# Two-layer network of recurrent and mLSTM mixers with routed experts

A Trainium2 kernel in Tile, and a series of changes to it. Each change is traced through the code, then its result is given.

The kernel runs two layers over a residual stream `x` kept in SBUF: layer 0 mixes tokens with a gated linear recurrence, layer 1 with an mLSTM, and each ends in a mixture of 32 experts with two experts per token. `moe` walks the experts in 16 pairs; for each pair a one-hot table yields up to 64 token slots per expert, an indirect DMA gathers those rows from DRAM, TensorE runs gate, up and down products, and one-hot matmuls scatter the weighted result into `x`. Tokens beyond 64 per expert take a further window under `tc.If(m > CAP)`, and those beyond 128 take a dynamic loop. Expert weights stream through a ring of buffers, and the gather, the scatter of the previous pair and the matmuls of the current pair are interleaved through the `fill` steps of `gate_up`. The framework derives all semaphores from tile accesses, so slots, tags and the order of the conditional blocks decide what may overlap.

## The inputs

The reference program's inputs, by name, type and shape:

~~~text
x: float32 [1, 512, 1024]
c: float32 [1, 1024]
ctx: float32 [1, 256, 1024]
c_ctx: float32 [1024]
l0_ada_w: float32 [1024, 6144]
l0_ada_b: float32 [6144]
l0_norm1_g: float32 [1024]
l0_norm2_g: float32 [1024]
l0_rg_w_in: float32 [1024, 2560]
l0_rg_conv_w: float32 [4, 1280]
l0_rg_conv_b: float32 [1280]
l0_rg_w_a: float32 [2, 10, 128, 128]
l0_rg_b_a: float32 [2, 1280]
l0_rg_w_x: float32 [2, 10, 128, 128]
l0_rg_b_x: float32 [2, 1280]
l0_rg_lambda: float32 [2, 1280]
l0_rg_w_out: float32 [1280, 1024]
l0_moe_w_grp: float32 [1024, 4]
l0_moe_b_grp: float32 [4]
l0_moe_w_exp: float32 [1024, 32]
l0_moe_b_exp: float32 [32]
l0_moe_w_gate: float32 [32, 1024, 512]
l0_moe_w_up: float32 [32, 1024, 512]
l0_moe_w_down: float32 [32, 512, 1024]
l1_ada_w: float32 [1024, 6144]
l1_ada_b: float32 [6144]
l1_norm1_g: float32 [1024]
l1_norm2_g: float32 [1024]
l1_ml_w_in: float32 [1024, 3104]
l1_ml_b_gates: float32 [32]
l1_ml_norm_g: float32 [1024]
l1_ml_w_out: float32 [1024, 1024]
l1_moe_w_grp: float32 [1024, 4]
l1_moe_b_grp: float32 [4]
l1_moe_w_exp: float32 [1024, 32]
l1_moe_b_exp: float32 [32]
l1_moe_w_gate: float32 [32, 1024, 512]
l1_moe_w_up: float32 [32, 1024, 512]
l1_moe_w_down: float32 [32, 512, 1024]
final_norm_g: float32 [1024]
~~~

## The kernel

This version passes the check below. Parts that the changes do not touch are left out, as marked.

~~~python
from contextlib import ExitStack
import concourse.bass as bass
import concourse.tile as tile
from concourse import mybir
F32 = mybir.dt.float32
F32R = mybir.dt.float32r
BF = mybir.dt.bfloat16
I32 = mybir.dt.int32
AF = mybir.ActivationFunctionType
OP = mybir.AluOpType
AX = mybir.AxisListType
PSUM = bass.MemoryType.PSUM
ET = mybir.EngineType
P = 128
D = 1024
KD = D // P
SEQ = 512
CTX = 256
NTOK = SEQ + CTX
NT0 = NTOK // P
GRID_W = 64
ROWS = SEQ // GRID_W
EPS = 1e-6
DR = 1280
NB = DR // P
CONVW = 4
NE = 32
NG = 4
EG = 8
F = 512
CAP = 64
NPAIR = NE // 2
BIG = 1.0e30
class Net:
    def __init__(self, tc, A, out):
        self.tc, self.nc, self.A, self.out = tc, tc.nc, A, out
        nc = self.nc
        self.mod = nc.dram_tensor("mod_rows", (2, 4, 2, D), F32, kind="Internal").ap()
        self.hd = [nc.dram_tensor(f"h2_rows{l}", ((NT0 if l == 0 else 4) * P + 1, D), F32, kind="Internal").ap()
                   for l in range(2)]
    def consts(self, ctx):
        tc, nc = self.tc, self.nc
        cp = ctx.enter_context(tc.tile_pool(name="consts", bufs=1))
        self.cp = cp
        jp = cp.tile([P, P], F32, name="jp")
        nc.gpsimd.iota(jp, pattern=[[1, P]], base=0, channel_multiplier=-1, allow_small_or_imprecise_dtypes=True)
        self.ident = cp.tile([P, P], F32, name="ident")
        nc.vector.tensor_scalar(self.ident, jp, 0.0, None, op0=OP.is_equal)
        self.identb = cp.tile([P, P], BF, name="identb")
        nc.vector.tensor_scalar(self.identb, jp, 0.0, None, op0=OP.is_equal)
        self.before = cp.tile([P, P], BF, name="before")
        nc.vector.tensor_scalar(self.before, jp, 0.0, None, op0=OP.is_gt)
        self.onesb = cp.tile([P, P], BF, name="onesb")
        nc.vector.memset(self.onesb, 1.0)
        self.sel = cp.tile([P, 2], F32, name="sel")
        nc.vector.tensor_reduce(self.sel, self.ident.rearrange("p (j i) -> p i j", i=32)[:, 0:2, :], AX.X, OP.add)
        self.esel = cp.tile([12, 12, 32], F32, name="esel")
        nc.vector.memset(self.esel, 0.0)
        nc.vector.tensor_copy(self.esel[:, :, 0:2], self.ident[0:12, 0:12].unsqueeze(2).to_broadcast([12, 12, 2]))
        self.cT = cp.tile([P, KD, 32], F32, name="cT")
        nc.vector.memset(self.cT, 0.0)
        self.modT = cp.tile([P, 2, 2, KD, 2], F32, name="modT")
        self.iota64 = cp.tile([P, P], F32, name="iota64")
        nc.gpsimd.iota(self.iota64.rearrange("p (a b) -> p a b", a=2), pattern=[[0, 2], [1, 64]], base=0,
                       channel_multiplier=0, allow_small_or_imprecise_dtypes=True)
        self.iota1 = cp.tile([P, P], F32, name="iota1")
        nc.gpsimd.iota(self.iota1, pattern=[[1, P]], base=1, channel_multiplier=0,
                       allow_small_or_imprecise_dtypes=True)
        self.tile0 = cp.tile([P, NT0], F32, name="tile0")
        nc.gpsimd.iota(self.tile0, pattern=[[P, NT0]], base=0, channel_multiplier=0,
                       allow_small_or_imprecise_dtypes=True)
        self.pidx = cp.tile([P, 1], F32, name="pidx")
        nc.gpsimd.iota(self.pidx, pattern=[[0, 1]], base=0, channel_multiplier=1, allow_small_or_imprecise_dtypes=True)
        self.ada_b = cp.tile([12, 2, 512], F32, name="ada_b")
    def ada_cond(self):
# ... lines 76 to 78 left out
        with tc.tile_pool(name="cond", bufs=1) as p, tc.tile_pool(name="condp", bufs=1, space=PSUM) as pp:
            cr = p.tile([16, P], F32, name="cr")
            nc.sync.dma_start(cr[0:8, :], A["c"].rearrange("b (k d) -> (b k) d", d=P))
            nc.sync.dma_start(cr[8:16, :], A["c_ctx"].rearrange("(k d) -> k d", d=P))
            cs = p.tile([16, P], F32, name="cs")
            nc.scalar.activation(cs, cr, AF.Silu)
            pt = pp.tile([P, 16], F32, name="pt")
            nc.tensor.transpose(pt, cs, self.ident[0:16, 0:16])
            nc.vector.tensor_copy(self.cT[:, :, 0:2], pt.rearrange("p (i k) -> p k i", i=2))
    def ada_load(self, l, n, pool, tag="ws"):
        w = pool.tile([P, KD, 256], F32, name=tag)
        self.nc.sync.dma_start(w, self.A[f"l{l}_ada_w"][:, n * 256:(n + 1) * 256].rearrange("(k p) f -> p k f", p=P))
        return w
    def ada_mm(self, l, n, w, psum, work):
        nc, A = self.nc, self.A
        v, q = divmod(n, 4)
        ps = psum.tile([P, 512], F32, name="pg")
# ... lines 96 to 101 left out
        part = work.tile([P, 256], F32, name="part", bufs=1)
        nc.scalar.activation(part, ps[:, 0:256], AF.Copy)
        ps2 = psum.tile([P, 512], F32, name="pg")
# ... lines 105 to 114 left out
        else:
            nc.tensor.matmul(ps2[0:2, 0:256], self.sel, part, start=True, stop=True)
            row = work.tile([2, 256], F32, name="mrow", bufs=1)
            if v == 4:
                g2 = work.tile([2, 256], F32, name="g2row", bufs=1)
# ... lines 120 to 125 left out
    def mod_bcast(self, t, l, v, i):
        src = self.mod[l, v, i]
        self.nc.sync.dma_start(t, bass.AP(tensor=src.tensor, offset=src.offset, ap=[[0, P], [1, D]]))
    def rstd(self, ss, n, width):
        nc = self.nc
        nc.vector.tensor_scalar(ss[:, 0:n], ss[:, 0:n], 1.0 / width, EPS, op0=OP.mult, op1=OP.add)
        nc.scalar.activation(ss[:, 0:n], ss[:, 0:n], AF.Sqrt)
        nc.vector.reciprocal(ss[:, 0:n], ss[:, 0:n])
    def norm_T(self, l, xt, hhi, hlo, lat_perm, psum, work):
        nc = self.nc
        ss = work.tile([P, NT0], F32, name="ss")
        xn = work.tile([P, NT0, D], F32, name="xn")
# ... lines 138 to 142 left out
        for k in range(KD):
            pt = psum.tile([P, 2, 512], F32, name="pa")
# ... lines 145 to 147 left out
            hf = work.tile([P, NTOK], F32, name="hf", bufs=2)
# ... lines 149 to 158 left out
    def split(self, hi, lo, x, eng_lo):
        self.nc.scalar.activation(hi, x, AF.Copy)
        eng_lo.tensor_sub(lo, x, hi.bitcast(F32))
    def rg_small(self, l=0):
        tc, nc, A = self.tc, self.nc, self.A
        cp = self.cp
        svT = cp.tile([P, 126], F32, name="svT")
        self.g1T = [svT[:, 0:8], svT[:, 118:126]]
        with tc.tile_pool(name="sv", bufs=1) as p, tc.tile_pool(name="svp", bufs=1, space=PSUM) as pp:
            sv = p.tile([126, P], F32, name="sv")
# ... lines 169 to 175 left out
            pt = pp.tile([P, 126], F32, name="ptsv")
# ... lines 177 to 180 left out
            hb = cp.tile([P, 2, 2 * NB], F32, name="hb")
# ... lines 182 to 184 left out
            s = p.tile([P, 6, 20], F32, name="sps")
# ... lines 186 to 198 left out
            self.cl = cp.tile([P, 2, 20], F32, name="cl")
            nc.vector.tensor_scalar(self.cl[:, 0, :], s[:, 4, :], -4.0, None, op0=OP.mult)
            nc.vector.tensor_scalar(self.cl[:, 1, :], s[:, 4, :], -2.0, None, op0=OP.mult)
    def rg_mixer(self, ctx_y):
        tc, nc, A = self.tc, self.nc, self.A
        self.y = ctx_y.tile([P, NB, NTOK], F32, name="yrg")
        with ExitStack() as st:
            hp = st.enter_context(tc.tile_pool(name="h0", bufs=1))
            wsp = st.enter_context(tc.tile_pool(name="ws", bufs=3))
            hhi = hp.tile([P, KD, NTOK], F32R, name="hhi")
            hlo = hp.tile([P, KD, NTOK], F32R, name="hlo")
            pa = st.enter_context(tc.tile_pool(name="pa", bufs=2, space=PSUM))
            pb = st.enter_context(tc.tile_pool(name="pb", bufs=2, space=PSUM))
            with tc.tile_pool(name="n0", bufs=1) as wk:
                xt = wk.tile([P, NT0, D], F32, name="xt")
# ... lines 214 to 224 left out
            with tc.tile_pool(name="m0", bufs=2) as wk, tc.tile_pool(name="m1", bufs=1) as w1:
                def load(c0):
                    w = wsp.tile([P, KD, 256], F32, name="ws")
                    nc.sync.dma_start(w, A["l0_rg_w_in"][:, c0:c0 + 256].rearrange("(k p) f -> p k f", p=P))
                    return w
                def proj(wt, c):
                    hi = wk.tile([P, KD, P], F32R, name="whi")
                    lo = wk.tile([P, KD, P], F32R, name="wlo")
                    self.split(hi, lo, wt[:, :, c * P:(c + 1) * P], nc.gpsimd)
                    ps = pa.tile([P, 2, 512], F32, name="pa")
                    for k in range(KD):
                        for j, (w, h) in enumerate(((hi, hhi), (hi, hlo), (lo, hhi))):
                            a, z = (k == 0 and j == 0), (k == KD - 1 and j == 2)
                            nc.tensor.matmul(ps[:, 1, :], w[:, k, :], h[:, k, CTX:NTOK], start=a, stop=z)
                            nc.tensor.matmul(ps[:, 0, 256:512], w[:, k, :], h[:, k, 0:CTX], start=a, stop=z)
                    return ps.rearrange("p a b -> p (a b)")[:, 256:1024]
                uc = {}
                def stage_a(s, w):
                    for c in range(2):
                        b = 2 * s + c
                        ps = proj(w, c)
                        up = wk.tile([P, 773], F32, name="up")
# ... lines 247 to 251 left out
                        u = wk.tile([P, NTOK], F32, name="uc", bufs=4)
# ... lines 253 to 260 left out
                def stage_b(s, wg):
                    q4, a4, i4 = [], [], []
                    for c in range(2):
                        b = 2 * s + c
                        u = uc[b]
                        def gate(m):
                            ps = pb.tile([P, 1024], F32, name="pg")
                            nc.tensor.matmul(ps[:, 512:1024], wg[:, m, c, :], u[:, CTX:NTOK], start=True, stop=True)
                            nc.tensor.matmul(ps[:, 256:512], wg[:, m, c, :], u[:, 0:CTX], start=True, stop=True)
                            return ps[:, 256:1024]
                        for d in range(2):
                            v = d * NB + b
                            ps = gate(2 * d)
                            tr = wk.tile([P, NTOK], F32, name="tr")
                            nc.scalar.activation(tr, ps, AF.Tanh, scale=0.5, bias=self.ba[:, v:v + 1])
                            ps = gate(2 * d + 1)
                            ti = w1.tile([P, NTOK], F32, name=f"ti{2 * c + d}")
                            nc.scalar.activation(ti, ps, AF.Tanh, scale=0.5, bias=self.bx[:, v:v + 1])
                            q = w1.tile([P, NTOK], F32, name=f"q{2 * c + d}")
                            nc.scalar.activation(q, tr, AF.Exp, scale=self.cl[:, 0, v:v + 1],
                                                 bias=self.cl[:, 0, v:v + 1])
                            a = w1.tile([P, NTOK], F32, name=f"a{2 * c + d}")
# ... lines 283 to 304 left out
                def stage_c(s, w):
                    for c in range(2):
                        ps = proj(w, c)
                        g = wk.tile([P, NTOK], F32, name="gl", bufs=1)
                        nc.scalar.activation(g, ps, AF.Gelu_apprx_tanh)
                        nc.vector.tensor_mul(self.y[:, 2 * s + c, :], self.y[:, 2 * s + c, :], g)
                def load_gates(s):
                    wg = wk.tile([P, 4, 2, P], F32, name="wg")
                    for d in range(2):
                        for m, n in enumerate(("a", "x")):
                            nc.sync.dma_start(wg[:, 2 * d + m], A[f"l0_rg_w_{n}"][d, 2 * s:2 * s + 2]
                                              .rearrange("b i j -> i b j"))
                    return wg
                NS = NB // 2
# ... lines 319 to 335 left out
    def rg_out(self, x):
# ... lines 337 to 339 left out
        with tc.tile_pool(name="ro", bufs=1) as w1, tc.tile_pool(name="ro2", bufs=2) as wk, \
                tc.tile_pool(name="rop", bufs=4, space=PSUM) as pp:
            wo = w1.tile([P, NB, D], F32, name="wo")
# ... lines 343 to 345 left out
            gt = w1.tile([P, 2, D], F32, name="gt1")
            for i in range(2):
                self.mod_bcast(gt[:, i, :], 0, 0, i)
            for t in range(NT0):
                for h in range(2):
                    ps = pp.tile([P, 512], F32, name="po")
# ... lines 352 to 354 left out
                    tmp = wk.tile([P, 512], F32, name="tmp")
# ... lines 356 to 359 left out
    def moe_prep(self, l, x, NT, rt):
# ... lines 361 to 363 left out
        lg = rt.tile([P, NT, 36], F32, name="lg")
        with ExitStack() as st:
            w1 = st.enter_context(tc.tile_pool(name="mp1", bufs=1))
            wk = st.enter_context(tc.tile_pool(name="mp2", bufs=2))
            pp = st.enter_context(tc.tile_pool(name="mpp", bufs=2, space=PSUM))
            z = w1.tile([1, D], F32, name="zrow")
            nc.vector.memset(z, 0.0)
            nc.sync.dma_start(hd[0:1, :], z)
            wr = w1.tile([P, KD, 36], F32, name="wr")
            nc.sync.dma_start(wr[:, :, 0:NG], A[f"l{l}_moe_w_grp"].rearrange("(k p) g -> p k g", p=P))
            nc.sync.dma_start(wr[:, :, NG:36], A[f"l{l}_moe_w_exp"].rearrange("(k p) g -> p k g", p=P))
            rb = w1.tile([P, 36], F32, name="rb")
# ... lines 376 to 379 left out
            g2 = w1.tile([P, len(conds), D], F32, name="g2b")
            sh = w1.tile([P, len(conds), D], F32, name="sh2b")
# ... lines 382 to 384 left out
            for t in range(NT):
                i = 1 if l == 0 and t < 2 else 0
                xs = x[:, off + t, :]
                h = wk.tile([P, D], F32, name="h2")
                ss = wk.tile([P, 1], F32, name="ss2")
# ... lines 390 to 394 left out
                hT = wk.tile([P, KD, P], F32, name="h2T")
                for a in range(2):
                    pt = pp.tile([P, 4, P], F32, name="pt")
# ... lines 398 to 400 left out
                pl = pp.tile([P, 36], F32, name="pl")
# ... lines 402 to 404 left out
            def bc(a, *shape):
                return a.to_broadcast([P, NT] + list(shape))
            V = nc.vector
            gl = lg[:, :, 0:NG]
            el = lg[:, :, NG:36]
            m = w1.tile([P, NT, 1], F32, name="m")
            V.tensor_reduce(m.rearrange("p t o -> p (t o)"), gl, AX.X, OP.max)
            eg = w1.tile([P, NT, NG], F32, name="eg")
            V.tensor_sub(eg, gl, bc(m, NG))
            nc.scalar.activation(eg, eg, AF.Exp)
            psel = w1.tile([P, NT, 1], F32, name="psel")
            V.tensor_reduce(psel.rearrange("p t o -> p (t o)"), eg, AX.X, OP.add)
            V.reciprocal(psel, psel)
            pos = w1.tile([P, NE], F32, name="pos")
            nc.gpsimd.iota(pos, pattern=[[1, NE]], base=0, channel_multiplier=0,
                           allow_small_or_imprecise_dtypes=True)
            def first(vals, n, oh, mx, tag):
                V.tensor_reduce(mx.rearrange("p t o -> p (t o)"), vals, AX.X, OP.max)
                V.tensor_tensor(oh, vals, bc(mx, n), OP.is_lt)
                pn = pos[:, 0:n].unsqueeze(1).to_broadcast([P, NT, n])
                V.scalar_tensor_tensor(oh, oh, 64.0, pn, op0=OP.mult, op1=OP.add)
                mi = w1.tile([P, NT, 1], F32, name="mi" + tag)
                V.tensor_reduce(mi.rearrange("p t o -> p (t o)"), oh, AX.X, OP.min)
                V.tensor_tensor(oh, pn, bc(mi, n), OP.is_equal)
            og = w1.tile([P, NT, NG], F32, name="og")
            first(gl, NG, og, m, "g")
            V.tensor_scalar(og, og, 1.0, BIG, op0=OP.subtract, op1=OP.mult)
            e1 = w1.tile([P, NT, NE], F32, name="e1")
            V.tensor_add(e1.rearrange("p t (g e) -> p t g e", e=EG), el.rearrange("p t (g e) -> p t g e", e=EG),
                         og.unsqueeze(3).to_broadcast([P, NT, NG, EG]))
            m1 = w1.tile([P, NT, 1], F32, name="m1")
            o1 = w1.tile([P, NT, NE], F32, name="o1")
            first(e1, NE, o1, m1, "a")
            V.scalar_tensor_tensor(e1, o1, -BIG, e1, op0=OP.mult, op1=OP.add)
            m2 = w1.tile([P, NT, 1], F32, name="m2")
            o2 = w1.tile([P, NT, NE], F32, name="o2")
# ... lines 441 to 447 left out
            wt = w1.tile([P, NT, NE], F32, name="wt")
# ... lines 449 to 451 left out
            asg = w1.tile([P, NT, NE], BF, name="asg")
            V.tensor_add(asg, o1, o2)
            cum = w1.tile([P, NT, NE], BF, name="cum")
# ... lines 455 to 457 left out
            tot = w1.tile([P, NE], BF, name="tot")
            V.tensor_add(tot, cum[:, NT - 1, :], asg[:, NT - 1, :])
            pr = pp.tile([P, NT, NE], F32, name="pt")
            nc.tensor.matmul(pr, self.before, asg, start=True, stop=False)
            nc.tensor.matmul(pr, self.onesb, cum, start=False, stop=True)
            pc = pp.tile([P, NE], F32, name="pl")
            nc.tensor.matmul(pc, self.onesb, tot, start=True, stop=True)
            self.cnt = rt.tile([1, NE + NPAIR], I32, name="cnt")
            V.tensor_copy(self.cnt[:, 0:NE], pc[0:1, :])
            V.tensor_reduce(self.cnt[:, NE:], pc[0:1, :].rearrange("p (a b) -> p a b", b=2), AX.X, OP.max)
            self.rk = rt.tile([P, NE, NT], F32, name="rk")
# ... lines 469 to 471 left out
            self.tb = rt.tile([P, NT, 2], BF, name="tb")
# ... lines 473 to 475 left out
            self.wp = rt.tile([P, NT, NE, 3], BF, name="wp")
# ... lines 477 to 480 left out
    def moe(self, l, x, NT, wring, nring):
# ... lines 482 to 484 left out
        V = nc.vector
        with ExitStack() as st:
            rt = st.enter_context(tc.tile_pool(name="rt", bufs=1))
            pieces = {}
            def piece(name, e, h):
                w = wring.tile([P, 4, F], F32, name="wring")
                if name == "down":
                    w = w.rearrange("p a b -> p (a b)").rearrange("p (j d) -> p j d", j=2)
                    src = A[f"l{l}_moe_w_down"][e, h * 256:(h + 1) * 256, :].rearrange("(p j) d -> p j d", j=2)
                else:
                    src = A[f"l{l}_moe_w_{name}"][e, h * 512:(h + 1) * 512, :].rearrange("(p j) f -> p j f", j=4)
                nc.sync.dma_start(w, src)
                pieces[name, e, h] = w
# ... lines 498 to 507 left out
            wk = st.enter_context(tc.tile_pool(name="mw", bufs=2))
            w1 = st.enter_context(tc.tile_pool(name="mw1", bufs=1))
            pgu = st.enter_context(tc.tile_pool(name="pgu", bufs=1, space=PSUM))
            pdn = st.enter_context(tc.tile_pool(name="pdn", bufs=2, space=PSUM))
            ptr = st.enter_context(tc.tile_pool(name="ptr", bufs=2, space=PSUM))
            psc = st.enter_context(tc.tile_pool(name="psc", bufs=2, space=PSUM))
            conds = (0, 1) if l == 0 else (0,)
            gt = w1.tile([P, len(conds), D], F32, name="gt2b")
# ... lines 516 to 518 left out
            def table(p, off):
                oh = wk.tile([P, NT, 2, CAP], BF, name="oh")
                rk = self.rk[:, 2 * p:2 * p + 2, :]
                if off is not None:
                    r2 = w1.tile([P, 2, NT], F32, name="rkoff")
                    V.tensor_scalar(r2, rk, off, None, op0=OP.subtract)
                    rk = r2
                V.tensor_tensor(oh, self.iota64[:, 0:CAP].unsqueeze(1).unsqueeze(1).to_broadcast([P, NT, 2, CAP]),
                                rk.rearrange("p e t -> p t e").unsqueeze(3).to_broadcast([P, NT, 2, CAP]), OP.is_equal)
                return oh
            def slots(p, oh, r, idx):
                ps = ptr.tile([P, 8], F32, name="tr")
# ... lines 531 to 536 left out
                s = w1.tile([P, 8], F32, name="slot")
                nc.scalar.activation(s, ps, AF.Copy)
                V.tensor_add(r[:, 0:1], s[:, 0:1], s[:, 1:2])
                V.tensor_copy(idx, r[:, 0:1])
                for lo, hi, c in ((0, CAP, 2), (CAP, P, 5)):
                    V.tensor_add(s[lo:hi, 0:1], s[lo:hi, c:c + 1], s[lo:hi, c + 1:c + 2])
                    V.tensor_add(r[lo:hi, 1:2], s[lo:hi, 0:1], s[lo:hi, c + 2:c + 3])
# ... lines 544 to 546 left out
            def onehot(oht, r):
                rt_ = w1.tile([P, NT], F32, name="rt_")
                V.tensor_scalar(rt_, self.tile0[:, 0:NT], r, -1.0, op0=OP.subtract, op1=OP.mult)
                V.tensor_tensor(oht.rearrange("p (t n) -> p t n", n=P),
                                self.iota1.unsqueeze(1).to_broadcast([P, NT, P]),
                                rt_.unsqueeze(2).to_broadcast([P, NT, P]), OP.is_equal)
            def gather(idx, xg):
                nc.gpsimd.indirect_dma_start(out=xg, out_offset=None, in_=hd,
                                             in_offset=bass.IndirectOffsetOnAxis(ap=idx[:, 0:1], axis=0))
            def tokens_T(xg, xT):
                for h in range(2):
                    pt = ptr.tile([P, 4, P], F32, name="tr")
                    for j in range(4):
                        nc.tensor.transpose(pt[:, j, :], xg[:, h * 512 + j:h * 512 + 512:4], self.ident)
                    nc.scalar.activation(xT[:, 4 * h:4 * h + 4, :], pt, AF.Copy)
            def scatter_tile(t, h, lhsT, ys):
                ps = psc.tile([P, 512], F32, name="ps")
                for i, y in enumerate(ys):
                    nc.tensor.matmul(ps, lhsT, y, start=i == 0, stop=i == len(ys) - 1)
                xs = x[:, off + t, h * 512:(h + 1) * 512]
                V.tensor_add(xs, xs, ps)
            def weigh(yh, yl, parts, eng):
                y = wk.tile([P, 512], F32, name="yw")
                for k, ps, r, g in parts:
                    V.scalar_tensor_tensor(y[k], ps, r[:, 1:2], g[:, 0, :], op0=OP.mult, op1=OP.mult)
                if l == 0:
                    y2 = w1.tile([P, 512], F32, name="yw2")
                    for k, ps, r, g in parts:
                        V.scalar_tensor_tensor(y2[k], ps, r[:, 2:3], g[:, 1, :], op0=OP.mult, op1=OP.mult)
                    V.tensor_add(y, y, y2)
                nc.scalar.activation(yh, y, AF.Copy)
                eng.tensor_sub(yl, y, yh.bitcast(F32))
            def gate_up(p, xT, fill):
                e = (2 * p, 2 * p + 1)
                step = 0
                pg = pgu.tile([P, F], F32, name="pg")
                pu = pgu.tile([P, F], F32, name="pu")
                for h in range(2):
                    for n, ps in (("gate", pg), ("up", pu)):
                        for j in range(4):
                            for i in range(2):
                                nc.tensor.matmul(ps[64 * i:64 * i + 64, :], xT[:, 4 * h + j, 64 * i:64 * i + 64],
                                                 pieces[n, e[i], h][:, j, :], start=h == 0 and j == 0,
                                                 stop=h == 1 and j == 3)
                            for f in fill.pop(step, ()):
                                f()
                            step += 1
                s = w1.tile([P, F], F32, name="sg")
                nc.scalar.activation(s, pg, AF.Silu)
                V.tensor_mul(s, s, pu)
                return s
            def hidden_T(s):
                hT = w1.tile([P, 4, P], F32, name="hT")
                pt = ptr.tile([P, 4, P], F32, name="tr")
                for h in range(2):
                    for j in range(2):
                        nc.tensor.transpose(pt[:, 2 * h + j, :], s[:, 256 * h + j:256 * h + 256:2], self.ident)
                    nc.scalar.activation(hT[:, 2 * h:2 * h + 2, :], pt[:, 2 * h:2 * h + 2, :], AF.Copy)
                return hT
            def down(p, hT, c, yh, yl, r):
                pd = pdn.tile([P, 512], F32, name="pd")
                for h in range(2):
                    for j in range(2):
                        for i in range(2):
                            nc.tensor.matmul(pd[64 * i:64 * i + 64, :], hT[:, 2 * h + j, 64 * i:64 * i + 64],
                                             pieces["down", 2 * p + i, h][:, j, c * 512:(c + 1) * 512],
                                             start=h == 0 and j == 0, stop=h == 1 and j == 1)
                weigh(yh[:, c, :], yl[:, c, :], ((slice(0, P), pd, r, gt[:, :, c * 512:(c + 1) * 512]),), nc.gpsimd)
            dup = w1.tile([P, 2, 2, CAP], F32, name="dup")
            for c in range(2):
                V.tensor_copy(dup[:, :, c, :], self.ident.rearrange("p (i s) -> p i s", i=2))
            xgm = w1.tile([P, D], F32, name="xgm")
            xTm = w1.tile([P, KD, P], F32, name="xTm")
            sm = w1.tile([P, 2, 256], F32, name="sm")
            hm = w1.tile([P, 2, 2, P], F32, name="hm")
            rd = w1.tile([P, 2, 4], F32, name="rd")
            rmt = w1.tile([P, 2, 4], F32, name="rmt")
            rm = [rmt[:, 0, :], rmt[:, 1, :]]
            rl = w1.tile([P, 4], F32, name="rl")
            idm = w1.tile([P, 1], I32, name="idm")
            idl = w1.tile([P, 1], I32, name="idl")
            yh2 = w1.tile([P, 2, 512], F32R, name="yh2")
            yl2 = w1.tile([P, 2, 512], F32R, name="yl2")
            nw = 3 if l == 0 else 2
            def more_up(p, i, r):
                ps = psc.tile([P, 512], F32, name="ps")
                nc.tensor.matmul(ps[:, 0:nw], dup[:, i].rearrange("p a b -> p (a b)"), r[:, 0:nw], start=True, stop=True)
                V.tensor_copy(rd[:, i, 0:nw], ps[:, 0:nw])
                ps = psc.tile([P, 512], F32, name="ps")
                for c, n in enumerate(("gate", "up")):
                    for h in range(2):
                        for j in range(4):
                            for a in range(2):
                                nc.tensor.matmul(ps[64 * a:64 * a + 64, 256 * c:256 * c + 256],
                                                 xTm[:, 4 * h + j, 64 * i:64 * i + 64],
                                                 pieces[n, 2 * p + i, h][:, j, 256 * a:256 * a + 256],
                                                 start=h == 0 and j == 0, stop=h == 1 and j == 3)
                nc.scalar.activation(sm[:, i, :], ps[:, 0:256], AF.Silu)
                V.tensor_mul(sm[:, i, :], sm[:, i, :], ps[:, 256:512])
            def more_down(p, i):
                pt = ptr.tile([P, 4, P], F32, name="tr")
                for j in range(2):
                    nc.tensor.transpose(pt[:, j, :], sm[:, i, j:256:2], self.ident)
                nc.scalar.activation(hm[:, i], pt[:, 0:2, :], AF.Copy)
                pd = pdn.tile([P, 512], F32, name="pd")
                for h in range(2):
                    for j in range(2):
                        for a in range(2):
                            nc.tensor.matmul(pd[64 * a:64 * a + 64, :], hm[:, i, j, 64 * h:64 * h + 64],
                                             pieces["down", 2 * p + i, h][:, j, a * 512:(a + 1) * 512],
                                             start=h == 0 and j == 0, stop=h == 1 and j == 1)
                ks = [slice(64 * c, 64 * c + 64) for c in range(2)]
                weigh(yh2[:, i, :], yl2[:, i, :],
                      [(k, pd[k], rd[k, i, :], gt[k, :, c * 512:(c + 1) * 512]) for c, k in enumerate(ks)], V)
            def more_scatter(i):
                oht = w1.tile([P, NT * P], F32R, name="oht2")
                onehot(oht, rd[:, i, 0:1])
                for t in range(NT):
                    for c in range(2):
                        k = slice(64 * c, 64 * c + 64)
                        scatter_tile(t, c, oht[k, t * P:(t + 1) * P], (yh2[k, i, :], yl2[k, i, :]))
            def more_prep(p, r, idx, off, xg):
                slots(p, table(p, off), r, idx)
                gather(idx, xg)
            roff = w1.tile([P, 1], F32, name="roff")
            rr, xgs = {}, {}
            order = order[::-1]
            def load(n):
                for _ in range(n):
                    if order:
                        piece(*order.pop())
            def cnt(p):
                return nc.values_load(self.cnt[0:1, NE + p:NE + p + 1], min_val=0, max_val=NT * P)
            def each(p, f, *a):
                for i in range(2):
                    n = nc.values_load(self.cnt[0:1, 2 * p + i:2 * p + i + 1], min_val=0, max_val=NT * P)
                    with tc.If(n > CAP):
                        f(p, i, *a) if f is not more_scatter else f(i)
            def prepare(p):
                rr[p] = wk.tile([P, 4], F32, name="slotr", bufs=4)
                idx = wk.tile([P, 1], I32, name="idx")
                oh = table(p, None)
                def step():
                    slots(p, oh, rr[p], idx)
                    xgs[p] = w1.tile([P, D], F32, name="xg")
                    gather(idx, xgs[p])
                return step
            def further(p, m):
                with tc.If(m > CAP):
                    more_prep(p, rm[p % 2], idm, float(CAP), xgm)
            def scatter_more(p, m):
                with tc.If(m > CAP):
                    each(p, more_scatter)
            load(nring)
            prepare(0)()
            xT = w1.tile([P, KD, P], F32, name="xT")
            tokens_T(xgs[0], xT)
            prepare(1)()
            m = cnt(0)
            further(0, m)
            nxt = prepare(2)
            todo = []
            for p in range(NPAIR):
                fill = {}
                if nxt:
                    fill[4 if p else 0] = [nxt]
                for i, f in enumerate(todo):
                    fill.setdefault(16 - len(todo) + i, []).append(f)
                if p > 0:
                    fill.setdefault(3, []).append(lambda: scatter_more(p - 1, m0))
                s = gate_up(p, xT, fill)
                if p + 1 < NPAIR:
                    xT = w1.tile([P, KD, P], F32, name="xT")
                    tokens_T(xgs[p + 1], xT)
                with tc.If(m > CAP):
                    with tc.If(m > 2 * CAP):
                        V.memset(roff, 2.0 * CAP)
                        with tc.For_i(2 * CAP, m, CAP) as o:
                            xg = w1.tile([P, D], F32, name="xgl")
                            more_prep(p, rl, idl, roff, xg)
                            tokens_T(xg, xTm)
                            for i in range(2):
                                n = nc.values_load(self.cnt[0:1, 2 * p + i:2 * p + i + 1], min_val=0, max_val=NT * P)
                                with tc.If(n > o):
                                    more_up(p, i, rl)
                                    more_down(p, i)
                                    more_scatter(i)
                            V.tensor_scalar(roff, roff, float(CAP), None, op0=OP.add)
                    tokens_T(xgm, xTm)
                    each(p, more_up, rm[p % 2])
                load(8)
                hT = hidden_T(s)
                oht = w1.tile([P, NT * P], F32R, name="oht")
                onehot(oht, rr[p][:, 0:1])
                nxt = prepare(p + 3) if p + 3 < NPAIR else None
                m0 = m
                if p + 1 < NPAIR:
                    m = cnt(p + 1)
                    further(p + 1, m)
                with tc.If(m0 > CAP):
                    each(p, more_down)
                yh = w1.tile([P, 2, 512], F32R, name="yh")
                yl = w1.tile([P, 2, 512], F32R, name="yl")
                down(p, hT, 0, yh, yl, rr[p])
                down(p, hT, 1, yh, yl, rr[p])
                load(4)
                todo = [lambda t=t, c=c, oht=oht, yh=yh, yl=yl: scatter_tile(t, c, oht[:, t * P:(t + 1) * P],
                                                                             (yh[:, c, :], yl[:, c, :]))
                        for c in range(2) for t in range(NT)]
            scatter_more(NPAIR - 1, m0)
            for f in todo:
                f()
    def ml_in(self, x, sp):
        tc, nc, A = self.tc, self.nc, self.A
        V = nc.vector
        W = A["l1_ml_w_in"]
        self.qT = sp.tile([P, 4, SEQ], F32, name="qT")
        self.kT = sp.tile([P, 4, SEQ], F32, name="kT")
        self.kt = sp.tile([P, NT0, 512], F32, name="kt")
        self.v1 = sp.tile([P, NT0, 8, 129], F32, name="v1")
        self.og = sp.tile([P, 4, D], F32, name="og")
        self.li = sp.tile([64, NTOK], F32, name="li")
        self.lf = sp.tile([64, NTOK], F32, name="lf")
        nc.gpsimd.memset(self.v1[:, :, :, 128:129], 1.0)
        with ExitStack() as st:
            hp = st.enter_context(tc.tile_pool(name="h1", bufs=1))
            wsp = st.enter_context(tc.tile_pool(name="ws1", bufs=2))
            hhi = hp.tile([P, KD, NTOK], F32R, name="hhi")
            hlo = hp.tile([P, KD, NTOK], F32R, name="hlo")
            pa = st.enter_context(tc.tile_pool(name="pa1", bufs=2, space=PSUM))
            pb = st.enter_context(tc.tile_pool(name="pb1", bufs=2, space=PSUM))
            with tc.tile_pool(name="n1", bufs=1) as wk:
                self.norm_T(1, x, hhi, hlo, True, pa, wk)
            with tc.tile_pool(name="i1", bufs=2) as wk, tc.tile_pool(name="i2", bufs=1) as w1:
                ng = w1.tile([P, D], F32, name="ng")
                g = A["l1_ml_norm_g"]
                nc.sync.dma_start(ng, bass.AP(tensor=g.tensor, offset=g.offset, ap=[[0, P], [1, D]]))
                def load(c0, n):
                    w = wsp.tile([P, KD, n], F32, name="ws")
                    nc.sync.dma_start(w, W[:, c0:c0 + n].rearrange("(k p) f -> p k f", p=P))
                    return w
                def split(w, n=256):
                    parts = []
                    for a in range(2):
                        hi = wk.tile([P, 4, n], F32R, name="whi", bufs=3)
                        lo = wk.tile([P, 4, n], F32R, name="wlo", bufs=3)
                        self.split(hi, lo, w[:, 4 * a:4 * a + 4, :], nc.gpsimd)
                        parts.append((hi, lo))
                    return parts
                def chan(ps, parts, c, t0, t1):
                    for k in range(KD):
                        hi, lo = parts[k // 4]
                        for j, (w, h) in enumerate(((hi, hhi), (hi, hlo), (lo, hhi))):
                            nc.tensor.matmul(ps, w[:, k % 4, c * P:(c + 1) * P], h[:, k, t0:t1],
                                             start=k == 0 and j == 0, stop=k == KD - 1 and j == 2)
                def toks(ps, parts, t):
                    for k in range(KD):
                        hi, lo = parts[k // 4]
                        for j, (w, h) in enumerate(((hi, hhi), (hi, hlo), (lo, hhi))):
                            nc.tensor.matmul(ps, h[:, k, t * P:(t + 1) * P], w[:, k % 4, :],
                                             start=k == 0 and j == 0, stop=k == KD - 1 and j == 2)
                wg0 = w1.tile([P, KD, 32], F32, name="wg0")
                nc.sync.dma_start(wg0, W[:, 3072:3104].rearrange("(k p) f -> p k f", p=P))
                bg = w1.tile([P, 1], F32, name="bg")
# ... lines 811 to 814 left out
                wgp = wsp.tile([P, KD, 4, 32], F32, name="ws")
# ... lines 816 to 818 left out
                ps = pa.tile([P, 2, 512], F32, name="pa")
# ... lines 820 to 826 left out
                for i in range(12):
                    parts = split(load(256 * i, 256))
                    if i < 4:
                        for c in range(2):
                            blk = 2 * (i % 2) + c
                            ps = pa.tile([P, 512], F32, name="pa")
# ... lines 833 to 837 left out
                        if i >= 2:
                            for t in range(2):
                                ps = pa.tile([P, 512], F32, name="pa")
                                toks(ps[:, 0:256], parts, t)
                                nc.scalar.activation(self.kt[:, t, 256 * (i - 2):256 * (i - 1)], ps[:, 0:256], AF.Copy)
                    elif i < 8:
                        for t in range(NT0):
                            ps = pa.tile([P, 512], F32, name="pa")
# ... lines 846 to 849 left out
                    else:
                        for t in range(4):
                            ps = pa.tile([P, 512], F32, name="pa")
# ... lines 853 to 858 left out
    def ml_att(self, st, yT):
        tc, nc = self.tc, self.nc
        V = nc.vector
        w1 = st.enter_context(tc.tile_pool(name="at1", bufs=1))
        rows = tc.tile_pool(name="rows", bufs=1)
        rw = rows.__enter__()
        ppo = st.enter_context(tc.tile_pool(name="ato", bufs=2, space=PSUM))
        ppw = st.enter_context(tc.tile_pool(name="atw", bufs=2, space=PSUM))
        pps = st.enter_context(tc.tile_pool(name="ats", bufs=2, space=PSUM))
        dirs = ((0, 32), (32, 64))
        li, lf = self.li, self.lf
        ab = rw.tile([64, NTOK], F32, name="ab")
# ... lines 871 to 875 left out
        ones = rw.tile([64, CTX], F32, name="ones")
        V.memset(ones, 1.0)
        m = rw.tile([64, NTOK], F32, name="mrow1")
        fc = rw.tile([64, NTOK], F32, name="fc")
# ... lines 880 to 889 left out
        r, g = li, w1.tile([64, NTOK], F32, name="grow")
        V.tensor_sub(r, li, fc)
        V.tensor_sub(g, fc, m)
        win = rw.tile([64, SEQ], F32, name="win")
        wst = rw.tile([64, NTOK], F32, name="wst")
        V.memset(wst, 0.0)
        emn = rw.tile([64, SEQ], F32, name="emn")
# ... lines 897 to 905 left out
        rT = w1.tile([P, 4, 64], F32, name="rT")
        eT = w1.tile([P, 4, 64], F32, name="eT")
        sT = w1.tile([P, NT0, 64], F32, name="sT")
        for src, dst, o, n in ((wst, sT, 0, NT0), (r, rT, CTX, 4), (emn, eT, 0, 4)):
            pt = ppw.tile([P, 512], F32, name="pw")
# ... lines 911 to 913 left out
        for t in range(4):
            pt = ppw.tile([P, 512], F32, name="pw")
# ... lines 916 to 918 left out
        qw = w1.tile([P, 2, 4, SEQ], F32, name="qw")
        selh = rw.tile([64, 2, 8, 64], F32, name="selh")
        for d, (a, z) in enumerate(dirs):
            V.tensor_copy(selh[:, d], self.ident[0:64, a:a + 8].unsqueeze(2).to_broadcast([64, 8, 64]))
        dec = w1.tile([P, 2, 4, 4], F32, name="dec")
        for d, (a, z) in enumerate(dirs):
            for b in range(4):
                pw = ppw.tile([P, 512], F32, name="pw")
# ... lines 927 to 932 left out
        wk = st.enter_context(tc.tile_pool(name="at2", bufs=2))
        C = w1.tile([P, 2, 4, 4, 129], F32, name="C")
        for d in range(2):
            seq = [(0, 1)] + ([(2,), (3,), (4,)] if d == 0 else [(5,), (4,), (3,)])
            for i, ts in enumerate(seq):
                pc = ppo.tile([P, 2, 512], F32, name="po")
                kws = []
                for t in ts:
                    kw = wk.tile([P, 8, 64], F32, name="kw", bufs=3)
# ... lines 942 to 959 left out
        mask = w1.tile([P, 2, P], BF, name="mask")
        jp = w1.tile([P, P], F32, name="jp2")
# ... lines 962 to 964 left out
        hs = w1.tile([P, 4, 8, P], F32, name="hs")
        for h in range(8):
            b, q0 = h // 2, 64 * (h % 2)
            ps = pps.tile([P, 512], F32, name="ps")
# ... lines 969 to 972 left out
            for d in range(2):
                row = 32 * d + h
                pw = ppw.tile([P, 512], F32, name="pw")
# ... lines 976 to 979 left out
                w = wk.tile([P, 4, P], F32, name=f"w{d}")
# ... lines 981 to 984 left out
            for cp in range(2):
                po = ppo.tile([P, 2, 512], F32, name="po")
# ... lines 987 to 993 left out
                den = wk.tile([P, 2, 2], F32, name="den")
# ... lines 995 to 1003 left out
        for c in range(4):
            sq = wk.tile([P, 8, P], F32, name="sq", bufs=1)
            nc.scalar.activation(sq, hs[:, c], AF.Square)
            ss = wk.tile([P, 8], F32, name="ssh")
# ... lines 1008 to 1011 left out
            for a in range(2):
                pt = ppw.tile([P, 4, P], F32, name="pw")
# ... lines 1014 to 1018 left out
    def ml_out(self, x, yT):
        tc, nc, A = self.tc, self.nc, self.A
        with tc.tile_pool(name="mo", bufs=1) as w1, tc.tile_pool(name="mo2", bufs=2) as wk, \
                tc.tile_pool(name="mop", bufs=4, space=PSUM) as pp:
            wo = w1.tile([P, KD, D], F32, name="wo1")
# ... lines 1024 to 1026 left out
            gt = w1.tile([P, D], F32, name="gt11")
            self.mod_bcast(gt, 1, 0, 0)
            for t in range(4):
                for h in range(2):
                    ps = pp.tile([P, 512], F32, name="po1")
# ... lines 1032 to 1034 left out
                    tmp = wk.tile([P, 512], F32, name="tmp1")
# ... lines 1036 to 1038 left out
    def final(self, x):
        tc, nc, A = self.tc, self.nc, self.A
        with tc.tile_pool(name="fin", bufs=2) as wk, tc.tile_pool(name="fin1", bufs=1) as w1:
            fg = w1.tile([P, D], F32, name="fg")
            g = A["final_norm_g"]
            nc.sync.dma_start(fg, bass.AP(tensor=g.tensor, offset=g.offset, ap=[[0, P], [1, D]]))
            for t in range(4):
                xs = x[:, 2 + t, :]
                y = wk.tile([P, D], F32, name="yf")
                ss = wk.tile([P, 1], F32, name="ssf")
                nc.scalar.activation(y, xs, AF.Square, accum_out=ss)
                self.rstd(ss, 1, D)
                nc.vector.scalar_tensor_tensor(y, xs, ss, fg, op0=OP.mult, op1=OP.mult)
                nc.sync.dma_start(self.out[0, t * P:(t + 1) * P, :], y)
def body(tc, A, out, upto=None, dbg=None):
    nc = tc.nc
    with ExitStack() as ctx:
# ... lines 1056 to 1059 left out
        ypool = tc.tile_pool(name="ypool", bufs=1, side="right")
        yp = ypool.__enter__()
        n.rg_mixer(yp)
        xp = ctx.enter_context(tc.tile_pool(name="xp", bufs=1))
        x = xp.tile([P, NT0, D], F32, name="xres")
# ... lines 1065 to 1069 left out
        with tc.tile_pool(name="wring", bufs=12) as wring:
            n.moe(0, x, NT0, wring, 12)
        if upto == "moe0":
            nc.sync.dma_start(dbg["x"].rearrange("(t p) d -> p t d", p=P), x)
            return
        lat = lambda a: a.rearrange("(t p) d -> p t d", p=P)
        sp = tc.tile_pool(name="store", bufs=1, side="right")
        store = sp.__enter__()
        n.ml_in(x, store)
        with tc.tile_pool(name="yTp", bufs=1) as yTp:
            yT = yTp.tile([P, KD, SEQ], F32, name="yT")
            with ExitStack() as st:
                n.ml_att(st, yT)
            n.ml_out(x, yT)
# ... lines 1084 to 1087 left out
        with tc.tile_pool(name="wring2", bufs=13) as wring:
            n.moe(1, x, 4, wring, 13)
# ... lines 1090 to 1092 left out
_INS = ["x", "c", "ctx", "c_ctx"]
for _l, _m in ((0, ["rg_w_in", "rg_conv_w", "rg_conv_b", "rg_w_a", "rg_b_a", "rg_w_x", "rg_b_x", "rg_lambda",
                    "rg_w_out"]),
               (1, ["ml_w_in", "ml_b_gates", "ml_norm_g", "ml_w_out"])):
    _INS += [f"l{_l}_{_n}" for _n in ["ada_w", "ada_b", "norm1_g", "norm2_g"] + _m +
             ["moe_w_grp", "moe_b_grp", "moe_w_exp", "moe_b_exp", "moe_w_gate", "moe_w_up", "moe_w_down"]]
_INS.append("final_norm_g")
def kernel(**inputs):
    import numpy as np
    import concourse.bacc as bacc
    from concourse.bass_utils import run_bass_kernel_spmd
    nc = bacc.Bacc("TRN2", target_bir_lowering=False, num_devices=1)
    arrays, A = {}, {}
    for name in _INS:
        a = np.ascontiguousarray(inputs[name])
        arrays[f"in_{name}_dram"] = a
        A[name] = nc.dram_tensor(f"in_{name}_dram", a.shape, mybir.dt.from_np(a.dtype), kind="ExternalInput").ap()
    out = nc.dram_tensor("out_0_dram", (1, SEQ, D), F32, kind="ExternalOutput").ap()
    with tile.TileContext(nc) as tc:
        body(tc, A, out)
    r = run_bass_kernel_spmd(nc, [arrays], core_ids=[0])
    return r.results[0]["out_0_dram"]
~~~

## The check

Each version is built for the chip and then run in the instruction-level simulator with its race detector on. The run must end, and the outputs must be finite and agree with the reference within bounds. A version can fail by a data race (a PSUM bank conflict among them), a semaphore race, a deadlock, NaN or inf, wrong values, a read of memory that it has not written, or a refusal by the build. The simulator fills memory that was never written with NaN and refuses most reads of bytes that still belong to an earlier tile. Tile gives a tile its slot at its first write; tiles of one tag take their slots in the order in which the code first writes them, while other ready work may be reordered; a deadlock over slots is found when the kernel is built.

## Change 1, to the kernel above

~~~diff
--- before.py
+++ after.py
@@ -748,6 +748,8 @@
                 yh = w1.tile([P, 2, 512], F32R, name="yh")
                 yl = w1.tile([P, 2, 512], F32R, name="yl")
                 down(p, hT, 0, yh, yl, rr[p])
+                with tc.If(m0 > CAP):
+                    each(p, more_scatter)
                 down(p, hT, 1, yh, yl, rr[p])
                 load(4)
                 todo = [lambda t=t, c=c, oht=oht, yh=yh, yl=yl: scatter_tile(t, c, oht[:, t * P:(t + 1) * P],
~~~

The change adds, between the two `down` calls of each pair, a block under `m0 > CAP` that calls `more_scatter` through `each`, and leaves the existing `scatter_more` calls in place. Two things are to be checked: whether each expert's rows in `yh2` and `yl2` are added to `x` exactly once, and whether `yh`, `yl` and `oht` keep their contents across the new block until their last reader.

`scatter_more(p - 1, m0)` at step 3 of `gate_up` covers pairs 0 to 14, and `scatter_more(NPAIR - 1, m0)` after the loop covers pair 15. At each of these calls `m0` is the count of the pair being scattered. The added block calls `more_scatter` for pair p in iteration p, after `more_down`. The next writers of `rd`, `yh2` and `yl2` are `more_up` and `more_down` of iteration p + 1, which stand behind that iteration's `gate_up`. Both scatters of a pair therefore read the same rows and the same token numbers, and `V.tensor_add(xs, xs, ps)` accumulates.

The new block writes `oht2`, `rt_`, `ps` and `x`. `oht`, `yh` and `yl` have tags of their own and stay intact until the `todo` entries read them.

Layer 0 spreads 2 × 768 = 1536 assignments over 32 experts, 48 on average, so an expert more than a third above the mean passes `CAP` = 64. For each such expert the tokens of rank 64 to 127 receive their contribution twice, and the residual stream is wrong.

Verdict: it gives wrong values.

Result: the version gave wrong values.

~~~text
output 0 (1, 512, 1024): relative error 5.334e-01 (under 2e-2 is asked for); farthest at (0, 113, 956): 27.623048782348633 for -38.395511627197266
~~~

## Change 2, to the kernel above

~~~diff
--- before.py
+++ after.py
@@ -726,11 +726,9 @@
                             more_prep(p, rl, idl, roff, xg)
                             tokens_T(xg, xTm)
                             for i in range(2):
-                                n = nc.values_load(self.cnt[0:1, 2 * p + i:2 * p + i + 1], min_val=0, max_val=NT * P)
-                                with tc.If(n > o):
-                                    more_up(p, i, rl)
-                                    more_down(p, i)
-                                    more_scatter(i)
+                                more_up(p, i, rl)
+                                more_down(p, i)
+                                more_scatter(i)
                             V.tensor_scalar(roff, roff, float(CAP), None, op0=OP.add)
                     tokens_T(xgm, xTm)
                     each(p, more_up, rm[p % 2])
~~~

The change removes the `n > o` test inside the `For_i` loop, so `more_up`, `more_down` and `more_scatter` run for both experts of the pair in every iteration. Two things are to be checked: whether an expert with no tokens left in the window adds exactly zero to `x`, and whether `rd`, `sm`, `hm`, `yh2` and `yl2` hold nothing still needed when the loop overwrites them.

`table` compares `self.iota64[:, 0:CAP]`, values 0 to 63, with `rk` minus `roff`, which starts at 128 and grows by 64, equal to `o`. `self.before` is strict, so an expert of n tokens has ranks 0 to n - 1. With n ≤ o the difference of each of its tokens is negative and all 64 slots stay unfilled, like the tail of a partly filled window, which the guarded code also computes. Such a slot has token number 0: `gather` fetches row 0 of `hd`, zeroed through `z`, so the gate and up products and their result are 0. `onehot` compares 0 - 128t with 1 to 128 and never matches. `scatter_tile` adds 0.

Inside the loop `more_up` fills `rd` and `sm`, `more_down` fills `hm`, `yh2` and `yl2`, and `more_down` and `more_scatter` consume them in the same iteration. Pair p - 1 has left through `scatter_more` at step 3 of `gate_up`, ahead of the loop. Pair p's second window waits in `xgm` and `rm[p % 2]`, which the loop never writes, and its `more_up` comes after the loop. Nothing live is overwritten.

Verdict: it passes the check.

Result: the version passed the check.

## Change 3, on top of change 2

~~~diff
--- before.py
+++ after.py
@@ -565,17 +565,15 @@
                     nc.tensor.matmul(ps, lhsT, y, start=i == 0, stop=i == len(ys) - 1)
                 xs = x[:, off + t, h * 512:(h + 1) * 512]
                 V.tensor_add(xs, xs, ps)
-            def weigh(yh, yl, parts, eng):
-                y = wk.tile([P, 512], F32, name="yw")
-                for k, ps, r, g in parts:
-                    V.scalar_tensor_tensor(y[k], ps, r[:, 1:2], g[:, 0, :], op0=OP.mult, op1=OP.mult)
+            def weigh(yh, yl, ps, r, g, k=slice(0, P)):
+                y = w1.tile([P, 512], F32, name="yw")[k]
+                V.scalar_tensor_tensor(y, ps, r[:, 1:2], g[:, 0, :], op0=OP.mult, op1=OP.mult)
                 if l == 0:
-                    y2 = w1.tile([P, 512], F32, name="yw2")
-                    for k, ps, r, g in parts:
-                        V.scalar_tensor_tensor(y2[k], ps, r[:, 2:3], g[:, 1, :], op0=OP.mult, op1=OP.mult)
+                    y2 = w1.tile([P, 512], F32, name="yw2")[k]
+                    V.scalar_tensor_tensor(y2, ps, r[:, 2:3], g[:, 1, :], op0=OP.mult, op1=OP.mult)
                     V.tensor_add(y, y, y2)
                 nc.scalar.activation(yh, y, AF.Copy)
-                eng.tensor_sub(yl, y, yh.bitcast(F32))
+                nc.gpsimd.tensor_sub(yl, y, yh.bitcast(F32))
             def gate_up(p, xT, fill):
                 e = (2 * p, 2 * p + 1)
                 step = 0
@@ -611,7 +609,7 @@
                             nc.tensor.matmul(pd[64 * i:64 * i + 64, :], hT[:, 2 * h + j, 64 * i:64 * i + 64],
                                              pieces["down", 2 * p + i, h][:, j, c * 512:(c + 1) * 512],
                                              start=h == 0 and j == 0, stop=h == 1 and j == 1)
-                weigh(yh[:, c, :], yl[:, c, :], ((slice(0, P), pd, r, gt[:, :, c * 512:(c + 1) * 512]),), nc.gpsimd)
+                weigh(yh[:, c, :], yl[:, c, :], pd, r, gt[:, :, c * 512:(c + 1) * 512])
             dup = w1.tile([P, 2, 2, CAP], F32, name="dup")
             for c in range(2):
                 V.tensor_copy(dup[:, :, c, :], self.ident.rearrange("p (i s) -> p i s", i=2))
@@ -655,9 +653,9 @@
                             nc.tensor.matmul(pd[64 * a:64 * a + 64, :], hm[:, i, j, 64 * h:64 * h + 64],
                                              pieces["down", 2 * p + i, h][:, j, a * 512:(a + 1) * 512],
                                              start=h == 0 and j == 0, stop=h == 1 and j == 1)
-                ks = [slice(64 * c, 64 * c + 64) for c in range(2)]
-                weigh(yh2[:, i, :], yl2[:, i, :],
-                      [(k, pd[k], rd[k, i, :], gt[k, :, c * 512:(c + 1) * 512]) for c, k in enumerate(ks)], V)
+                for c in range(2):
+                    k = slice(64 * c, 64 * c + 64)
+                    weigh(yh2[k, i, :], yl2[k, i, :], pd[k], rd[k, i, :], gt[k, :, c * 512:(c + 1) * 512], k)
             def more_scatter(i):
                 oht = w1.tile([P, NT * P], F32R, name="oht2")
                 onehot(oht, rd[:, i, 0:1])
@@ -694,9 +692,6 @@
             def further(p, m):
                 with tc.If(m > CAP):
                     more_prep(p, rm[p % 2], idm, float(CAP), xgm)
-            def scatter_more(p, m):
-                with tc.If(m > CAP):
-                    each(p, more_scatter)
             load(nring)
             prepare(0)()
             xT = w1.tile([P, KD, P], F32, name="xT")
@@ -709,11 +704,9 @@
             for p in range(NPAIR):
                 fill = {}
                 if nxt:
-                    fill[4 if p else 0] = [nxt]
+                    fill[0] = [nxt]
                 for i, f in enumerate(todo):
                     fill.setdefault(16 - len(todo) + i, []).append(f)
-                if p > 0:
-                    fill.setdefault(3, []).append(lambda: scatter_more(p - 1, m0))
                 s = gate_up(p, xT, fill)
                 if p + 1 < NPAIR:
                     xT = w1.tile([P, KD, P], F32, name="xT")
@@ -746,12 +739,13 @@
                 yh = w1.tile([P, 2, 512], F32R, name="yh")
                 yl = w1.tile([P, 2, 512], F32R, name="yl")
                 down(p, hT, 0, yh, yl, rr[p])
+                with tc.If(m0 > CAP):
+                    each(p, more_scatter)
                 down(p, hT, 1, yh, yl, rr[p])
                 load(4)
                 todo = [lambda t=t, c=c, oht=oht, yh=yh, yl=yl: scatter_tile(t, c, oht[:, t * P:(t + 1) * P],
                                                                              (yh[:, c, :], yl[:, c, :]))
                         for c in range(2) for t in range(NT)]
-            scatter_more(NPAIR - 1, m0)
             for f in todo:
                 f()
     def ml_in(self, x, sp):
@@ -1065,8 +1059,8 @@
         if upto == "rg":
             nc.sync.dma_start(dbg["x"].rearrange("(t p) d -> p t d", p=P), x)
             return
-        with tc.tile_pool(name="wring", bufs=12) as wring:
-            n.moe(0, x, NT0, wring, 12)
+        with tc.tile_pool(name="wring", bufs=13) as wring:
+            n.moe(0, x, NT0, wring, 13)
         if upto == "moe0":
             nc.sync.dma_start(dbg["x"].rearrange("(t p) d -> p t d", p=P), x)
             return
@@ -1083,8 +1077,8 @@
         if upto == "ml":
             nc.sync.dma_start(lat(dbg["x"]), x[:, 2:6, :])
             return
-        with tc.tile_pool(name="wring2", bufs=13) as wring:
-            n.moe(1, x, 4, wring, 13)
+        with tc.tile_pool(name="wring2", bufs=14) as wring:
+            n.moe(1, x, 4, wring, 14)
         if upto == "all":
             nc.sync.dma_start(lat(dbg["x"]), x[:, 2:6, :])
         n.final(x)
~~~

The change makes `weigh` handle one partition range per call with a single-buffered `yw`, moves the further scatter between the `down` calls, puts `nxt` at step 0, and enlarges both weight rings by one. Two things are to be checked: whether the single `xg` slot is released before the moved gather must write it, and whether each pair's `yh2` and `yl2` rows are added to `x` exactly once.

At step 0 the gather for pair p + 2 needs the one `xg` slot, held by pair p + 1. Its reader is `tokens_T(xgs[p + 1], xT)`, directly after `gate_up(p, xT, fill)`. `fill` now carries only `nxt` and `scatter_tile` entries, so no `tc.If` stands between gather and reader. Beyond `nxt` itself, none of the 16 steps reads `xgs[p + 2]` or `rr[p + 2]`. The gather can be held back while matmuls and transposes proceed; `tr` has two slots, and `slots` gives its own back after the copy into `s`. The slot then falls free ahead of the next conditional.

In iteration p, `more_down` writes pair p's rows and the block between the `down` calls scatters them. The step 3 entry and the call after the loop are both deleted, so each of the 16 pairs, the last included, is added once. `rd`, `yh2` and `yl2` are next written in iteration p + 1. The two 64-row calls of `weigh` cover all 128 rows, and each reads only the rows of `yw` that it wrote, so one buffer merely serialises them.

Verdict: it passes the check.

Result: the version passed the check.

## Change 4, to the kernel above

~~~diff
--- before.py
+++ after.py
@@ -709,7 +709,7 @@
             for p in range(NPAIR):
                 fill = {}
                 if nxt:
-                    fill[4 if p else 0] = [nxt]
+                    fill[0] = [nxt]
                 for i, f in enumerate(todo):
                     fill.setdefault(16 - len(todo) + i, []).append(f)
                 if p > 0:
~~~

The change places the `nxt` step, which runs `slots` and `gather` for a later pair, at step 0 of `gate_up` for every pair that has one, where it stood at step 4 for all but the first. Two things are to be checked: whether the single `xg` slot can be released by `tokens_T` before that gather must write it, and whether `slots` finds its `oh` table complete and a free `tr` slot at step 0.

`xg` lives in `w1` with one slot. In iteration 1 that slot holds `xgs[2]`, whose only reader is `tokens_T(xgs[p + 1], xT)` after `gate_up`. The gather for pair 3 now stands at step 0, and step 3 of the same `gate_up` emits `scatter_more(0, m0)`, a `tc.If` block, which is scheduled as one unit that outside work cannot interleave with. The gather in front of the block waits for the slot, the block waits for the gather, and the `tokens_T` that frees the slot stands behind the block. The circle is closed. Iteration 0 has no step 3 entry, so there its gather merely waits.

The weight ring stalls with it. Its 12 slots hold the 8 + 4 pieces loaded in iteration 0, whose remaining readers are behind the block, so `load(8)` of iteration 1 finds no slot.

The `oh` table was built by `prepare(3)` in iteration 0, and both `tr` slots come back through ScalarE copies of earlier work. `slots` is not what waits; the build stops on `xg`.

Verdict: it deadlocks.

Result: the version deadlocked.

~~~text
DeadlockException: Deadlock detected!
Tile xg_4093 (needed by I-4096, InstDMACopy from kernel.py::554) is waiting for a slot of tag 'xg' (without tag= or offset=, a tile's tag is its name) of pool 'mw1' (bufs=1); all of that tag's slots are held by xg_3373.
Tile wring_4763 (needed by I-4764, InstDMACopy from kernel.py::496) is waiting for a slot of tag 'wring' (without tag= or offset=, a tile's tag is its name) of pool 'wring' (bufs=12); all of that tag's slots are held by wring_3860, wring_3862, wring_3864, wring_3866, wring_3868, wring_3870, wring_3872, wring_3874, wring_4052, wring_4054, wring_4056, wring_4058.
If the tiles on a line above must be live at the same time, raise bufs= for their tag or give some of them another tag.
  line 1111, in kernel: with tile.TileContext(nc) as tc:
~~~

## Change 5, on top of change 3

~~~diff
--- before.py
+++ after.py
@@ -715,7 +715,7 @@
                     with tc.If(m > 2 * CAP):
                         V.memset(roff, 2.0 * CAP)
                         with tc.For_i(2 * CAP, m, CAP) as o:
-                            xg = w1.tile([P, D], F32, name="xgl")
+                            xg = w1.tile([P, D], F32, name="xg")
                             more_prep(p, rl, idl, roff, xg)
                             tokens_T(xg, xTm)
                             for i in range(2):
~~~

The change renames the tile that the `For_i` loop gathers into from `xgl` to `xg`, the name that `prepare` uses in the same pool `w1`. Two things are to be checked: whether `tokens_T` reads each iteration's rows before the next gather overwrites them, and whether the one `xg` slot holds no tile of `xgs` still to be read when the loop first writes it.

Within the loop `more_prep` gathers into `xg`, and `tokens_T(xg, xTm)` transposes it in the same iteration. The next gather must wait for those reads, and the default back edge is a full barrier, so no iteration loses its rows.

`w1` has one slot for tag `xg`. In iteration 0 step 0 of `gate_up` gathers `xgs[2]`, which takes the slot once `tokens_T(xgs[1], xT)` has released it. Its only reader is `tokens_T(xgs[2], xT)` in iteration 1. The block `with tc.If(m > CAP):` of iteration 0 now needs an `xg` slot as well, and as one unit it cannot start without it. The reader that would free the slot writes `tr` tiles, and the block's own `tr` tiles come first in the code. So the block waits for `xgs[2]`, and the reader of `xgs[2]` waits for the block.

The block's `more_up` and `more_down` also still read pair 0's 12 pieces, and the 13th piece is read behind the block, so all 13 `wring` slots stay held and the following `load(8)` starves. Slots are assigned whether or not the branch is taken, so the build deadlocks.

Verdict: it deadlocks.

Result: the version deadlocked.

~~~text
DeadlockException: Deadlock detected!
Tile wring_3842 (needed by I-3843, InstDMACopy from kernel.py::496) is waiting for a slot of tag 'wring' (without tag= or offset=, a tile's tag is its name) of pool 'wring' (bufs=13); all of that tag's slots are held by wring_3174, wring_3176, wring_3178, wring_3180, wring_3182, wring_3184, wring_3186, wring_3188, wring_3190, wring_3192, wring_3194, wring_3196, wring_3198.
Tile xg_3440 (needed by I-3425, BassTileConditionalBlock from kernel.py::714) is waiting for a slot of tag 'xg' (without tag= or offset=, a tile's tag is its name) of pool 'mw1' (bufs=1); all of that tag's slots are held by xg_3375.
If the tiles on a line above must be live at the same time, raise bufs= for their tag or give some of them another tag.
  line 1103, in kernel: with tile.TileContext(nc) as tc:
~~~
